# A change to a kernel

A Trainium2 kernel in Tile. Each change is traced through the code before it is run; then its result is given, and at the end why.

## The inputs

From the reference program:

~~~python
D_MODEL = 1024
BATCH = 1
SEQ = 512
DEPTH = 2
HEAD_DIM = 64
HGRN_WIDTH = D_MODEL // 4
HGRN_HEADS = HGRN_WIDTH // HEAD_DIM
HGRN_CHUNK = 64
FOURIER_WIDTH = D_MODEL // 4
FOURIER_GROUPS = FOURIER_WIDTH // HEAD_DIM
ATTN_WIDTH = D_MODEL // 2
ATTN_HEADS = ATTN_WIDTH // HEAD_DIM
MIX_WIDTH = HGRN_WIDTH + FOURIER_WIDTH + ATTN_WIDTH
DILATED_PATTERNS = ((128, 1), (512, 4), (2048, 16))
ROPE_THETA = 10000.0
D_FF = 4 * D_MODEL
RMS_EPS = 1e-6
NEG_BIG = -1e30
IN_SPLITS = (HGRN_WIDTH, HGRN_WIDTH, HGRN_WIDTH, HGRN_WIDTH, HGRN_WIDTH, FOURIER_WIDTH, ATTN_WIDTH, ATTN_WIDTH, ATTN_WIDTH)
IN_WIDTH = sum(IN_SPLITS)
SPLIT_POINTS = [sum(IN_SPLITS[:i + 1]) for i in range(len(IN_SPLITS) - 1)]
kernel_name = "hybrid_hgrn2_fnet_dilated_attn_encoder"
_drawn_inputs = setup_inputs
def setup_inputs(seed: int = 0) -> dict:
    key = jax.random.key(seed)
    ks = jax.random.split(key, 10)
    f32 = jnp.float32
    x = jax.random.normal(ks[0], (BATCH, SEQ, D_MODEL), f32)
    positions = jnp.broadcast_to(jnp.arange(SEQ, dtype=jnp.int32)[None, :], (BATCH, SEQ))
    attn_norm_w = 1.0 + 0.02 * jax.random.normal(ks[1], (DEPTH, D_MODEL), f32)
    w_in = jax.random.normal(ks[2], (DEPTH, D_MODEL, IN_WIDTH), f32) * D_MODEL ** -0.5
    hgrn_lower_bounds = 0.5 * jax.random.normal(ks[3], (DEPTH, 2, HGRN_WIDTH), f32)
    w_out = jax.random.normal(ks[4], (DEPTH, MIX_WIDTH, D_MODEL), f32) * MIX_WIDTH ** -0.5
    mlp_norm_w = 1.0 + 0.02 * jax.random.normal(ks[5], (DEPTH, D_MODEL), f32)
    w_up = jax.random.normal(ks[6], (DEPTH, D_MODEL, D_FF), f32) * D_MODEL ** -0.5
    w_down = jax.random.normal(ks[7], (DEPTH, D_FF, D_MODEL), f32) * D_FF ** -0.5
    final_norm_w = 1.0 + 0.02 * jax.random.normal(ks[8], (D_MODEL,), f32)
    return {"x": x, "positions": positions, "attn_norm_w": attn_norm_w, "w_in": w_in,
            "hgrn_lower_bounds": hgrn_lower_bounds, "w_out": w_out, "mlp_norm_w": mlp_norm_w,
            "w_up": w_up, "w_down": w_down, "final_norm_w": final_norm_w}
def setup_inputs(seed=0):
    import zlib
    import numpy as np
    out = dict(_drawn_inputs(seed))
    spreads = {}
    factors = {'attn_norm_w': 3.82, 'hgrn_lower_bounds': 5.764, 'final_norm_w': 2.994}
    for name, (base, spread) in spreads.items():
        noise = np.random.default_rng([zlib.crc32(name.encode()), seed]).standard_normal(out[name].shape)
        drawn = base * np.exp(spread * noise) if base else spread * noise
        out[name] = __import__('jax').numpy.asarray(drawn.astype(out[name].dtype))
    for name, factor in factors.items():
        out[name] = (out[name] * factor).astype(out[name].dtype)
    return out
~~~

## The kernel

This version passes the check below. Parts that the changes do not touch are left out, as marked.

~~~python
import math
from contextlib import ExitStack
import numpy as np
import concourse.bacc as bacc
import concourse.bass as bass
import concourse.tile as tile
from concourse import mybir
from concourse.bass_utils import run_bass_kernel_spmd
F32 = mybir.dt.float32
FR = mybir.dt.float32r
I32 = mybir.dt.int32
U8 = mybir.dt.uint8
AF = mybir.ActivationFunctionType
OP = mybir.AluOpType
PSUM = bass.MemoryType.PSUM
DRAM = bass.MemoryType.DRAM
D = 1024
S = 512
DEPTH = 2
DFF = 4096
P = 128
KT = D // P
EPS = 1e-6
NEG = -1e30
MAGIC = 12582912.0
NLEV = 5
COLD = 258
LN = (3.0, 3.5, 8.0)
LH = (5.0, 2.5, 2.0, 3.0, 1.0, 2.5)
LA = (5.0, 3.0, 0.8, 1.6)
LM = 2.0
HP = 400
DEEP = 2
START = "dqk{}1"
QUANT = 4
MANUAL = {mybir.EngineType.PE}
BUFS = {"gh": 9, "gm": 8, "ga": 10, "kl": 2, "th": 3, "tq": 3, "ta": 3, "rs": 6, "fss": 4, "ast": 3, "hw": 2,
        "wraw": 3, "wh": 2, "wl": 2, "xh": 1, "xl": 1, "rb": 1, "rr": 1, "pre": 2}
PBUFS = {"mm": 3, "sc": 2, "tr": 2, "pv": 1}
def _split12(a):
    a = np.asarray(a, np.float64)
    m, e = np.frexp(a)
    h = np.ldexp(np.rint(m * 4096.0), e - 12)
    l = (a - h).astype(np.float32).astype(np.float64)
    m, e = np.frexp(l)
    l = np.ldexp(np.rint(m * 4096.0), e - 12)
    return h.astype(np.float32), l.astype(np.float32)
def _constants():
    c = {}
    cf = np.zeros((P, 132), np.float32)
    cf[:, :128] = np.eye(P)
    cf[:, 128] = 1.0 / D
    cf[:64, 129] = 1.0 / 64
    cf[64:, 130] = 1.0 / 64
    inv = (10000.0 ** (-np.arange(0, 64, 2) / 64)).astype(np.float32)
    cf[:, 131] = np.tile(inv, 4)
    c["c_misc"] = cf
    u = np.arange(896)[None, :] - 384
    p = np.arange(P)[:, None]
    d = np.abs(u - p)
    cnt = (d <= 64).astype(int) + ((d % 4 == 0) & (d <= 256)) + (d % 16 == 0)
    lnc = np.full((P, 896), NEG, np.float32)
    lnc[cnt > 0] = np.log(cnt[cnt > 0].astype(np.float64)).astype(np.float32)
    c["c_lnc"] = lnc
    sel = np.zeros((P, 4, P), np.float32)
    for ch in range(4):
        for f in range(32):
            sel[32 * ch + f, ch, f::32] = 1.0
    c["c_sel"] = sel
    m = np.zeros((P, NLEV, 32), np.float32)
    s = (np.arange(P) % 32)[:, None]
    t = np.arange(32)[None, :]
    for lv in range(NLEV):
        b = 1 << lv
        m[:, lv] = (s // (2 * b) == t // (2 * b)) & (s // b != t // b)
    c["c_mask"] = m
    k = np.arange(64)
    ang = 2 * np.pi * (np.outer(k, k) % 64) / 64
    d1 = np.zeros((P, 2, P))
    for g in range(2):
        d1[64 * g:64 * g + 64, 0, 64 * g:64 * g + 64] = np.cos(ang) / 8.0
        d1[64 * g:64 * g + 64, 1, 64 * g:64 * g + 64] = np.sin(ang) / 8.0
    c["c_d1"] = np.stack(_split12(d1))
    tt = np.arange(S)
    sidx = np.arange(COLD)
    ang = 2 * np.pi * (np.outer(tt, sidx) % S) / S
    c2 = np.stack([np.cos(ang), np.sin(ang)]) / math.sqrt(S)
    c2 = c2.reshape(2, 4, P, COLD).transpose(0, 2, 1, 3)
    h, l = _split12(c2)
    c["c_d2"] = np.ascontiguousarray(np.stack([h[0], l[0], h[1], l[1]]).reshape(4, P, 4 * COLD))
    return c
def _inv2pi_parts():
    num = 159154943091895335768883763372514362034459645740456448747667344058896797634226535
    den = 10 ** len(str(num))
    out, tot = [], 0
    for sh in (14, 12, 12, 12, 12):
        num <<= sh
        q = num // den
        num -= q * den
        tot += sh
        out.append(float(q) * 2.0 ** (-tot))
    return out
class Trunk:
    def __init__(self, ctx, tc, t):
        self.tc, self.nc, self.t = tc, tc.nc, t
        pool = lambda name, bufs, **kw: ctx.enter_context(tc.tile_pool(name=name, bufs=bufs, **kw))
        self.cp = pool("cp", 1)
        self.ps = pool("ps", 1, space=PSUM)
        self.dr = pool("dr", 2, space=DRAM)
        self.clk = 0.0
        self.evt = {}
        self.wlist = self.weight_order()
        self.wnext = []
        self.fresh = []
        with tc.manual_schedule(engines=MANUAL):
            self.run()
    def mm(self, out, a, b, **kw):
        n = 1
        for d in out.shape[1:]:
            n *= d
        rate = 2400.0 if b.dtype == FR else 600.0 * 128.0 / max(32, out.shape[0])
        self.clk += max(n / rate, 0.026)
        self.nc.tensor.matmul(out, a, b, **kw)
    def tp(self, out, a, ident):
        self.clk += 0.107
        self.nc.tensor.transpose(out, a, ident)
    def weave(self, streams):
        live = [[g, 0.0] for g in streams]
        while live:
            while self.fresh:
                live.insert(0, [self.fresh.pop(), 0.0])
            times = [self.evt.get(w, 1e9) if isinstance(w, str) else w for _, w in live]
            i = next((i for i, w in enumerate(times) if w <= self.clk), None)
            if i is None:
                i = min(range(len(live)), key=lambda j: times[j])
                assert times[i] < 1e9, [w for _, w in live]
                self.clk = times[i]
            try:
                live[i][1] = next(live[i][0])
            except StopIteration:
                live.pop(i)
    def psum(self, tag, name):
        return self.ps.tile([P, 512], F32, tag=tag, name=name, bufs=PBUFS[tag])
    def buf(self, tag, shape, name, dt=F32):
        return self.cp.tile(shape, dt, tag=tag, name=name, bufs=BUFS[tag])
    def xk(self, k):
        return self.x[k // 2][:, k % 2, :]
    def setup(self):
        nc, cp, t = self.nc, self.cp, self.t
        self.one = cp.tile([P, 1], F32, name="one")
        nc.vector.memset(self.one, 1.0)
        self.preload(AF.Exp, self.one)
        self.nw = cp.tile([P, 2, DEPTH, KT], F32, name="nw")
        nc.sync.dma_start(self.nw, t["nw"])
        lbp = cp.tile([P, DEPTH, 4], F32, name="lbp")
        nc.sync.dma_start(lbp, t["lb"])
        self.lower_bounds(lbp)
        self.new_x("in")
        for k in range(KT):
            nc.sync.dma_start(self.xk(k), t["x"][:, k, :])
            if k == 0:
                self.prefetch()
        self.misc = cp.tile([P, 132], F32, name="misc")
        nc.sync.dma_start(self.misc, t["c_misc"])
        self.ident = self.misc[:, 0:128]
    def preload(self, func, src):
        nc = self.nc
        self.nc.scalar.activation(self.buf("pre", [P, 1], f"pre{len(self.wlist)}_{func.name}"), src, func)
    def setup_mixers(self):
        nc, cp, t = self.nc, self.cp, self.t
        self.lnc = cp.tile([P, 896], F32, name="lnc")
        self.mask = cp.tile([P, NLEV, 32], U8, name="mask")
        pos_i = self.buf("tq", [P, P], "pos_i", I32)
        for c in range(4):
            nc.sync.dma_start(pos_i[32 * c:32 * c + 32], t["pos"][c:c + 1, :].to_broadcast([32, P]))
        mf = self.buf("tq", [P, NLEV, 32], "mask_f")
        nc.sync.dma_start(mf, t["c_mask"])
        sel = self.buf("ga", [P, 4, P], "sel")
        nc.sync.dma_start(sel, t["c_sel"])
        nc.sync.dma_start(self.lnc, t["c_lnc"])
        nc.vector.tensor_copy(self.mask, mf)
        self.rope_args = (pos_i, sel)
    def new_x(self, name):
        self.x = [self.buf("gh", [P, 2, S], f"x_{name}{i}") for i in range(KT // 2)]
    def lower_bounds(self, lbp):
        nc, cp = self.nc, self.cp
        m = cp.tile([P, 4], F32, name="lbm")
        e = cp.tile([P, DEPTH, 4], F32, name="lbe")
        r = cp.tile([P, 4], F32, name="lbr")
        self.lb = cp.tile([P, DEPTH, 4], F32, name="lbv")
        self.oml = cp.tile([P, DEPTH, 4], F32, name="oml")
        nc.vector.tensor_tensor(m, lbp[:, 0], lbp[:, 1], op=OP.max)
        nc.vector.tensor_tensor(e, lbp, m[:, None, :].to_broadcast([P, DEPTH, 4]), op=OP.subtract)
        nc.scalar.activation(e, e, AF.Exp)
        nc.vector.tensor_tensor(r, e[:, 0], e[:, 1], op=OP.add)
        nc.vector.reciprocal(r, r)
        nc.vector.tensor_tensor(e, e, r[:, None, :].to_broadcast([P, DEPTH, 4]), op=OP.mult)
        nc.vector.tensor_tensor(self.lb[:, 0], e[:, 0], e[:, 0], op=OP.subtract)
        nc.vector.tensor_tensor(self.lb[:, 1], e[:, 0], e[:, 1], op=OP.add)
        nc.vector.tensor_tensor(self.lb[:, 1], self.lb[:, 1], e[:, 0], op=OP.subtract)
        nc.vector.tensor_scalar(self.oml, self.lb, -1.0, 1.0, op0=OP.mult, op1=OP.add)
    def rope_tables(self, pos_i, sel):
        nc, cp = self.nc, self.cp
        v = nc.vector
        tl = self.buf("ga", [P, 8, P], "rope_t")
        ang, acc, prod, rnd, a2 = (tl[:, i, :] for i in range(5))
        trig = tl[:, 5:7, :]
        a1 = self.buf("ga", [P, P], "rope_a1", FR)
        v.tensor_copy(ang, pos_i)
        v.tensor_scalar(ang, ang, self.misc[:, 131:132], None, op0=OP.mult)
        v.tensor_copy(a1, ang)
        a1 = a1.bitcast(F32)
        v.tensor_tensor(a2, ang, a1, op=OP.subtract)
        c = _inv2pi_parts()
        v.tensor_scalar(acc, a1, c[4], None, op0=OP.mult)
        for a, k in ((a2, 3), (a1, 3), (a2, 2)):
            v.scalar_tensor_tensor(acc, a, c[k], acc, op0=OP.mult, op1=OP.add)
        for a, k in ((a1, 2), (a2, 1), (a1, 1), (a2, 0), (a1, 0)):
            v.tensor_scalar(prod, a, c[k], None, op0=OP.mult)
            v.tensor_scalar(rnd, prod, MAGIC, MAGIC, op0=OP.add, op1=OP.subtract)
            v.tensor_tensor(prod, prod, rnd, op=OP.subtract)
            v.tensor_tensor(acc, acc, prod, op=OP.add)
        rope = self.buf("ga", [P, 2, S], "rope")
        self.rope = self.dr.tile([P, 2, S], F32, tag="drope", name="drope", bufs=1)
        for i, off in enumerate((0.25, 0.0)):
            if off:
                v.tensor_scalar(prod, acc, off, None, op0=OP.add)
            else:
                v.tensor_copy(prod, acc)
            for _ in range(2):
                v.tensor_scalar(rnd, prod, MAGIC, MAGIC, op0=OP.add, op1=OP.subtract)
                v.tensor_tensor(prod, prod, rnd, op=OP.subtract)
            tr = trig[:, i, :]
            nc.scalar.activation(tr, prod, AF.Sin, scale=2.0 * math.pi)
            ps = self.psum("tr", f"rope_ps{i}")
            for ch in range(4):
                self.mm(ps[:, ch * P:(ch + 1) * P], sel[:, ch, :], tr, start=True, stop=True)
            nc.scalar.activation(rope[:, i, :], ps, AF.Copy)
        nc.scalar.dma_start(self.rope, rope)
    def weight_order(self):
        w, o = self.t, []
        for l in range(DEPTH):
            for i in (4, 0, 1, 5, 2, 3, 6, 7, 8, 9, 10, 11, 12, 13, 18, 19, 14, 15, 16, 17, 20, 21, 22, 23):
                o.append((w["w_in"][l, i], f"in{l}_{i}"))
            for i in range(2):
                o.append((i, f"fc{l}_{i}"))
            for m in range(KT):
                o.append((w["w_out"][l, m], f"wo{l}_{m}"))
            for hf in range(2):
                for f in range(16):
                    o.append((w["w_up"][l, 16 * hf + f], f"up{l}_{16 * hf + f}"))
                if l < DEPTH - 1:
                    for m in range(KT):
                        for c in range(2):
                            o.append((w["w_dn"][hf, m, c], f"dn{l}_{hf}{m}{c}"))
                else:
                    for q in range(4):
                        for c in range(4):
                            o.append((w["w_dt"][hf, q, c], f"dt{l}_{hf}{q}{c}"))
        return o
    def prefetch(self):
        nc = self.nc
        if not self.wlist:
            return
        src, name = self.wlist.pop(0)
        h = self.buf("wh", [P, 1032], f"wh_{name}", FR)
        l = self.buf("wl", [P, 1032], f"wl_{name}", FR)
        if isinstance(src, int):
            nc.gpsimd.dma_start(h, self.t["c_d2"][2 * src])
            nc.gpsimd.dma_start(l, self.t["c_d2"][2 * src + 1])
        else:
            raw = self.buf("wraw", [P, 1024], f"wr_{name}")
            nc.sync.dma_start(raw, src)
            nc.scalar.activation(h[:, :1024], raw, AF.Copy)
            nc.vector.tensor_tensor(l[:, :1024], raw, h[:, :1024].bitcast(F32), op=OP.subtract)
        self.wnext.append((name, h, l))
    def weights(self, name, ahead=True):
        if not self.wnext:
            self.prefetch()
        n, h, l = self.wnext.pop(0)
        assert n == name, (n, name)
        if ahead and not self.wnext:
            self.prefetch()
        return h, l
    def mac3(self, out, triples, start, stop, by_tile=False):
        if by_tile:
            for i, tr in enumerate(triples):
                yield from self.mac3(out, [tr], start and i == 0, stop and i == len(triples) - 1)
                yield 0.0
            return
        seq = [(ah, bh) for ah, al, bh, bl in triples]
        seq += [(ah, bl) for ah, al, bh, bl in triples]
        seq += [(al, bh) for ah, al, bh, bl in triples]
        for i, (a, b) in enumerate(seq):
            self.mm(out, a, b, start=start and i == 0, stop=stop and i == len(seq) - 1, skip_group_check=True)
            if i % QUANT == QUANT - 1:
                yield 0.0
    def rsqrt_small(self, ps, n, name):
        nc = self.nc
        v = nc.vector
        m = self.buf("rs", [P, 8], f"m_{name}")[:, :n]
        s = self.buf("rs", [P, 8], f"s_{name}")[:, :n]
        y = self.buf("rs", [P, 8], f"y_{name}")[:, :n]
        v.tensor_scalar(m, ps, EPS, None, op0=OP.add)
        nc.scalar.activation(s, m, AF.Sqrt)
        v.reciprocal(y, s)
        v.tensor_tensor(s, y, y, op=OP.mult)
        v.tensor_tensor(s, s, m, op=OP.mult)
        v.tensor_scalar(s, s, -0.5, 1.5, op0=OP.mult, op1=OP.add)
# ... lines 310 to 332 left out
    def norm_stats(self, which, layer):
# ... lines 334 to 336 left out
        ps = self.psum("tr", f"nps{which}{layer}")
        for it in range(4):
            self.mm(ps[:, it:it + 1], acc[:, it * P:(it + 1) * P], self.misc[:, 128:129], start=True, stop=True)
        with self.tc.high_priority():
            rcol = self.rsqrt_small(ps[:, 0:4], 4, f"n{which}{layer}")
            if which == 0:
# ... lines 343 to 345 left out
        for it in range(4):
            self.mm(ps2[:, it * P:(it + 1) * P], rcol[:, it:it + 1].to_broadcast([P, P]), self.ident,
                    start=True, stop=True)
        rb = self.buf("rb", [P, S], f"rb{which}{layer}")
        nc.scalar.activation(rb, ps2, AF.Copy)
        self.rcol, self.rb = rcol, rb
        self.evt[f"rb{which}{layer}"] = self.clk
    def proj_T(self, name, by_tile=False, tag="mm"):
        h, l = self.weights(name)
        ps = self.psum(tag, f"mm_{name}")
        yield from self.mac3(ps, [(h[:, k * P:(k + 1) * P], l[:, k * P:(k + 1) * P], self.xh[:, k, :], self.xl[:, k, :])
                                  for k in range(KT)], True, True, by_tile)
        return ps
    def proj_tok(self, names, name, xh, xl, evac, tags=("mm", "mm")):
        n = len(tags)
        ps = [self.psum(tag, f"mt_{name}{i}") for i, tag in enumerate(tags)]
# ... lines 362 to 371 left out
    def hgrn_proj(self, layer, p):
        nc = self.nc
        v = nc.vector
        tags = (("mm", "mm", "mm"), ("sc", "sc", "pv"))[p]
        zq = yield from self.proj_T(f"in{layer}_{4 + p}", p == 0, tags[0])
        zz = []
        self.fresh.append(self.hgrn_gates(layer, p, zq, zz))
        for j in range(2):
            zz.append((yield from self.proj_T(f"in{layer}_{2 * p + j}", False, tags[1 + j])))
        self.evt[f"zp{layer}{p}"] = self.clk
    def hgrn_gates(self, layer, p, zq, zz):
# ... lines 383 to 385 left out
        yield f"zp{layer}{p}"
        with self.tc.high_priority(offset=HP):
            qn = self.buf("th", [P, S], f"hqn{layer}{p}")
            v.tensor_tensor(qn, zq, self.rb, op=OP.mult)
# ... lines 390 to 415 left out
    def hgrn_pad(self, lv, k):
        for lo in (0, 64):
            half = lambda z: z[lo:lo + 64].rearrange("p j s -> p (j s)").rearrange("p (n e b) -> p n e b", e=2, b=1 << lv)[:, :, lo // 64, :]
            self.nc.scalar.activation(half(self.kp[lv]), half(k), AF.Copy)
    def hgrn_values(self, layer):
        nc = self.nc
        self.hv = self.buf("gm", [P, 4, 256], f"hv{layer}")
        self.gs = self.buf("gm", [P, 2, S], f"gs{layer}")
        def ev(it, ps):
            nc.scalar.activation(self.hv[:, it, :], ps, AF.Copy, scale=self.rcol[:, it:it + 1])
        yield from self.proj_tok([f"in{layer}_6", f"in{layer}_7"], f"hi{layer}",
                                 lambda k: self.xh[:, k, :], lambda k: self.xl[:, k, :], ev)
        self.evt[f"hv{layer}"] = self.clk + 1.0
    def hgrn_gate(self, layer, p):
        nc = self.nc
        v = nc.vector
        zg = yield from self.proj_T(f"in{layer}_{8 + p}")
        gn = self.buf("th", [P, S], f"hgn{layer}{p}")
        v.tensor_tensor(gn, zg, self.rb, op=OP.mult)
        sg = self.buf("th", [P, S], f"hgs{layer}{p}")
        nc.scalar.activation(sg, gn, AF.Sigmoid)
        v.tensor_tensor(self.gs[:, p, :], gn, sg, op=OP.mult)
        self.evt[f"hg{layer}{p}"] = self.clk + 1.0
    def hgrn_levels(self, layer, p):
# ... lines 440 to 448 left out
        def groups(ps, kk, qq):
            for j in range(2):
                for it in range(4):
                    for g in range(4):
                        c0 = it * P + g * 32
                        cc = j * 128 + it * 32
                        mm(ps[32 * g:32 * g + 32, cc:cc + 32], kk[:, j, c0:c0 + 32], qq[:, j, c0:c0 + 32],
                           start=True, stop=True, skip_group_check=True)
        ps = self.psum(tag, f"hd{layer}{p}")
        groups(ps, k, qq)
        nc.scalar.activation(wt.rearrange("p a b c -> p (a b c)"), ps[:, 0:256], AF.Copy)
        yield 0.0
        at = f.rearrange("p j (a b) -> p j a b", b=P)
        hb = None
        blk = 1
        for lv in range(7):
# ... lines 465 to 467 left out
            elif blk == 32:
                hb = [self.psum(tag, f"hb{layer}{p}{j}") for j in range(2)]
                for j in range(2):
                    for it in range(4):
                        for w in range(2):
                            c0 = it * P + 64 * w
                            cs = slice(c0, c0 + 64)
                            mm(hb[j][64 * w:64 * w + 32, cs], k[0:64, j, c0:c0 + 32], q[0:64, j, cs], start=True, stop=True, skip_group_check=True)
                            mm(hb[j][64 * w + 32:64 * w + 64, cs], k[64:128, j, c0 + 32:c0 + 64], q[64:128, j, cs], start=True, stop=True, skip_group_check=True)
            else:
                for j in range(2):
                    for it in range(4):
                        c0, c1, c2 = it * P, it * P + 64, it * P + 128
                        mm(hb[j][0:64, c1:c2], k[0:64, j, c0:c1], q[0:64, j, c1:c2], start=True, stop=True, skip_group_check=True)
                        mm(hb[j][64:128, c0:c1], k[64:128, j, c1:c2], q[64:128, j, c0:c1], start=True, stop=True, skip_group_check=True)
                for j in range(2):
                    nc.scalar.activation(at[:, j].rearrange("p a b -> p (a b)"), hb[j], AF.Copy)
            nb = S // blk
            te = tot.rearrange("p (n e) -> p n e", e=2)
            if lv > 0:
# ... lines 488 to 491 left out
                te = tot.rearrange("p (n e) -> p n e", e=2)
            with self.tc.high_priority(offset=HP):
                for z, odd, lo in ((k, 0, 0), (k, 1, 64), (q, 1, 0), (q, 0, 64)):
                    zv = z[lo:lo + 64].rearrange("p j s -> p (j s)").rearrange("p (n e b) -> p n e b", e=2, b=blk)
# ... lines 496 to 523 left out
        ps = self.psum(("tr", "sc")[p], f"hs{layer}{p}")
        pss = ps.rearrange("p (j a c) -> p j a c", j=2, a=4)
        for j in range(2):
            h = 2 * p + j
            for a in range(3):
                for dr in range(2):
                    lo = 64 * dr
                    mm(pss[lo:lo + 64, j, a + dr, :], kt[:, j, a + dr, lo:lo + 64], self.hv[:, a + dr, 64 * h:64 * h + 64],
                       start=True, stop=True, skip_group_check=True)
        v.tensor_copy(st[0:64, :, 1, :], pss[0:64, :, 0, :])
        v.tensor_copy(st[64:128, :, 2, :], pss[64:128, :, 3, :])
# ... lines 535 to 541 left out
        yield self.clk + LH[3]
        po = self.psum("pv", f"ho{layer}{p}")
        for it in range(4):
            ss = slice(it * P, (it + 1) * P)
            for j in range(2):
                h = 2 * p + j
                mm(po[64 * j:64 * j + 64, ss], self.hv[:, it, 64 * h:64 * h + 64], at[:, j, it, :],
                   start=it == 0, stop=False, skip_group_check=True)
            for j in range(2):
                mm(po[64 * j:64 * j + 64, ss], st[:, j, it, :], q[:, j, ss], start=False, stop=it == 3, skip_group_check=True)
        sq = self.buf("ta", [P, S], f"hsq{layer}{p}")
        nc.scalar.activation(sq, po, AF.Square)
        yield self.clk + LH[4]
        pn = self.psum(("tr", "sc")[p], f"hn{layer}{p}")
        for it in range(4):
            mm(pn[:, 2 * it:2 * it + 2], sq[:, it * P:(it + 1) * P], self.misc[:, 129:131], start=True, stop=True)
        r = self.rsqrt_small(pn[:, 0:8], 8, f"h{layer}{p}")
        yield self.clk + LH[5]
        yield f"hg{layer}{p}"
        pb = self.psum(("tr", "sc")[p], f"hbc{layer}{p}")
        for it in range(4):
            for j in range(2):
                mm(pb[64 * j:64 * j + 64, it * P:(it + 1) * P], r[:, 2 * it + j:2 * it + j + 1].to_broadcast([P, 64]), self.ident,
                   start=True, stop=True, skip_group_check=True)
        rg = self.buf("ta", [P, S], f"hrg{layer}{p}")
        v.tensor_tensor(rg, self.gs[:, p, :], pb, op=OP.mult)
        og = self.buf("ta", [P, S], f"hog{layer}{p}")
        v.tensor_tensor(og, rg, po, op=OP.mult)
        self.mix_in(layer, p, og)
        self.evt[f"ho{layer}{p}"] = self.clk
    def mix_in(self, layer, k, val):
        m = self.buf("gm", [P, 2, S], f"mix{layer}{k}", FR)
        self.nc.scalar.activation(m[:, 0, :], val, AF.Copy)
        self.nc.vector.tensor_tensor(m[:, 1, :], val, m[:, 0, :].bitcast(F32), op=OP.subtract)
        self.mix[k] = m
        self.evt[f"mix{layer}{k}"] = self.clk + LM
    def rope_scale(self, layer):
        nc = self.nc
        self.rr = self.buf("rr", [P, 2, S], f"rr{layer}")
        nc.scalar.dma_start(self.rr, self.rope)
        for i in range(2):
            nc.gpsimd.tensor_tensor(self.rr[:, i, :], self.rr[:, i, :], self.rb, op=OP.mult)
    def attn_qk(self, layer, g, which):
        nc = self.nc
        v = nc.vector
        base = 10 + 4 * g + 2 * which
        p1 = yield from self.proj_T(f"in{layer}_{base}")
        p2 = yield from self.proj_T(f"in{layer}_{base + 1}")
        cos, sin = self.rr[:, 0, :], self.rr[:, 1, :]
        sc = 0.125 if which == 0 else 1.0
        hh = self.buf("ga", [P, 2, S], f"qkh{which}{layer}{g}", FR)
        ll = self.buf("ga", [P, 2, S], f"qkl{which}{layer}{g}", FR)
        dd = self.dr.tile([4, 192, S], F32, tag=f"d{which}", name=f"d{which}{layer}{g}")
        dl = self.dr.tile([4, 64, S], F32, tag="dl", name=f"dl{layer}{g}") if which else None
        for i, (a, b, op) in enumerate(((p1, p2, OP.subtract), (p2, p1, OP.add))):
            ta = self.buf("tq", [P, S], f"ra{which}{layer}{g}{i}")
            tb = self.buf("tq", [P, S], f"rb{which}{layer}{g}{i}")
            v.tensor_tensor(ta, a, cos, op=OP.mult)
            v.tensor_tensor(tb, b, sin, op=OP.mult)
            v.tensor_tensor(ta, ta, tb, op=op)
            nc.scalar.activation(hh[:, i, :], ta, AF.Copy, scale=sc)
            v.scalar_tensor_tensor(ll[:, i, :], ta, sc, hh[:, i, :].bitcast(F32), op0=OP.mult, op1=OP.subtract)
        hs, ls = (b.bitcast(F32).rearrange("p i t -> p (i t)") for b in (hh, ll))
        row = lambda d, a: d[:, a:a + 64, :].rearrange("h (r i) t -> h r (i t)", i=2)
        for a, b in (((64, hs), (128, ls), (0, ls)) if which == 0 else ((0, hs), (64, hs))):
            nc.sync.dma_start(row(dd, a), b)
        if which:
            nc.sync.dma_start(row(dl, 0), ls)
        return dd, dl
    def attn_proj(self, layer, g):
        nc = self.nc
        dq = yield from self.attn_qk(layer, g, 0)
        dk = yield from self.attn_qk(layer, g, 1)
        self.dqk[g] = (dq[0], dk[0], dk[1])
        self.evt[f"dqk{layer}{g}"] = self.clk + 4.0
        va = self.buf("ga", [P, 4, 256], f"va{layer}{g}")
        def ev(it, ps):
            nc.scalar.activation(va[:, it, :], ps, AF.Copy, scale=self.rcol[:, it:it + 1])
        yield from self.proj_tok([f"in{layer}_{18 + 2 * g}", f"in{layer}_{19 + 2 * g}"], f"cv{layer}{g}",
                                 lambda k: self.xh[:, k, :], lambda k: self.xl[:, k, :], ev)
        self.va[g] = va
        self.evt[f"va{layer}{g}"] = self.clk + 1.0
    def attn_load(self, layer, g, pr):
        nc = self.nc
        if pr:
            yield f"qk{layer}{g}0"
        yield f"dqk{layer}{g}"
        hs = slice(2 * pr, 2 * pr + 2)
        qs = self.buf("ga", [P, 2, S], f"qs{layer}{g}{pr}", FR)
        ks = self.buf("ga", [P, 2, S], f"ks{layer}{g}{pr}", FR)
        kl = self.buf("kl", [P, S], f"kl{layer}{g}{pr}", FR)
        dq, dk, dl = self.dqk[g]
        dq2 = dq[hs].rearrange("a r t -> (a r) t")
        nc.gpsimd.dma_start(qs, bass.AP(tensor=dq2.tensor, offset=dq2.offset + 64 * S, ap=[[S, P], [P * S, 2], [1, S]]))
        nc.gpsimd.dma_start(ks, dk[hs, 0:P, :].rearrange("a r t -> r a t"))
        nc.gpsimd.dma_start(kl, dl[hs].rearrange("a r t -> (a r) t"))
        self.qk[g, pr] = (qs, ks, kl)
        self.evt[f"qk{layer}{g}{pr}"] = max(self.clk, self.evt[f"dqk{layer}{g}"]) + LA[0]
    def attn_heads(self, layer):
        nc = self.nc
        v, mm = nc.vector, self.mm
        tiles = [(g, pr, it, j) for g in range(2) for pr in range(2) for it in range(4) for j in range(2)]
        n = len(tiles)
        sc_t, ready, pts, po = {}, {}, {}, {}
        def score(i):
            g, pr, it, j = tiles[i]
            qs, ks, kl = self.qk[g, pr]
            ss = slice(it * P, (it + 1) * P)
            nm = f"{layer}{g}{pr}{j}{it}"
            lo = slice(64 * j, 64 * j + 64)
            sc = self.psum("sc", f"sc{nm}")
            mm(sc, qs[:, j, ss], ks[:, j, :], start=True, stop=False)
            mm(sc, qs[lo, j, ss], kl[lo], start=False, stop=True)
            tt = self.buf("ta", [P, S], f"at{nm}")
            st4 = self.buf("ast", [P, 4], f"ast{nm}")
            v.tensor_tensor_reduce(tt, sc, self.lnc[:, 384 - it * P:384 - it * P + S], 1.0, -3e38, OP.add, OP.max, st4[:, 0:1])
            v.tensor_scalar(st4[:, 1:2], st4[:, 0:1], -1.0, None, op0=OP.mult)
            nc.scalar.activation(tt, tt, AF.Exp, bias=st4[:, 1:2], accum_out=st4[:, 2:3])
            v.reciprocal(st4[:, 3:4], st4[:, 2:3])
            v.tensor_scalar(tt, tt, st4[:, 3:4], None, op0=OP.mult)
            sc_t[i] = tt
            ready[i] = self.clk + LA[1]
        def turn(i):
            g, pr, it, j = tiles[i]
            if j == 0:
                pts[i // 2] = self.buf("ga", [P, 2, 4, P], f"pt{layer}{g}{pr}{it}")
            pt, tt = pts[i // 2], sc_t.pop(i)
            tr = self.psum("tr", f"at_tr{layer}{g}{pr}{j}{it}")
            for jt in range(4):
                self.tp(tr[:, jt * P:(jt + 1) * P], tt[:, jt * P:(jt + 1) * P], self.ident)
            nc.scalar.activation(pt[:, j], tr.rearrange("p (a b) -> p a b", b=P), AF.Copy)
            ready["t", i] = self.clk + LA[2]
        def value(i):
            g, pr, it, _ = tiles[i]
            ss = slice(it * P, (it + 1) * P)
            if it == 0:
                po[g, pr] = self.psum("pv", f"ao{layer}{g}{pr}")
            o, pt, va = po[g, pr], pts.pop(i // 2), self.va[g]
            for jt in range(4):
                for j in range(2):
                    hh = 2 * pr + j
                    mm(o[64 * j:64 * j + 64, ss], va[:, jt, 64 * hh:64 * hh + 64], pt[:, j, jt, :],
                       start=it == 0 and jt == 0, stop=jt == 3, skip_group_check=True)
            if it == 3:
                self.mix_in(layer, 4 + 2 * g + pr, o)
# ... lines 687 to 689 left out
        while vi < n // 2:
# ... lines 691 to 698 left out
            if si < n and si - ti < DEEP and (si // 2 - vi) < 3:
                g, pr, it, j = tiles[si]
                w = 0.0
                if it == 0 and j == 0:
                    w = max(self.evt.get(f"{e}", never) for e in (f"qk{layer}{g}{pr}", f"va{layer}{g}", START.format(layer)))
                if w < never:
                    pick.append((w, 0))
            if not pick:
                yield f"qk{layer}{g}{pr}"
                yield f"va{layer}{g}"
                yield START.format(layer)
                continue
            now = [c for w, c in pick if w <= self.clk]
# ... lines 712 to 727 left out
                    if g == 0:
                        self.fresh.append(self.attn_load(layer, 1, pr))
            yield 0.0
    def fourier(self, layer):
        nc, t = self.nc, self.t
        v = nc.vector
        us = []
        d1 = self.buf("tq", [P, 2, 256], f"d1{layer}", FR)
        nc.gpsimd.dma_start(d1, t["c_d1"].rearrange("h p a b -> p h (a b)"))
        for p in range(2):
            pu = yield from self.proj_T(f"in{layer}_{22 + p}")
            u = self.buf("gh", [P, 2, S], f"fu{layer}{p}", FR)
            nc.scalar.activation(u[:, 0, :], pu, AF.Copy)
            v.tensor_tensor(u[:, 1, :], pu, u[:, 0, :].bitcast(F32), op=OP.subtract)
            us.append(u)
        yield self.clk + 1.5
        ab = []
        for it in range(4):
            ps = self.psum("mm", f"f1{layer}{it}")
            ss = slice(it * P, (it + 1) * P)
            for p in range(2):
                yield from self.mac3(ps[:, p * 256:(p + 1) * 256], [(us[p][:, 0, ss], us[p][:, 1, ss], d1[:, 0, :], d1[:, 1, :])], p == 0, True)
            tm = self.buf("th", [P, S], f"ft{layer}{it}")
            nc.scalar.activation(tm, ps, AF.Copy, scale=self.rcol[:, it:it + 1])
            a = self.buf("gh", [P, 2, 2, 256], f"fab{layer}{it}", FR)
            nc.scalar.activation(a[:, 0].rearrange("p a b -> p (a b)"), tm, AF.Copy)
            v.tensor_tensor(a[:, 1].rearrange("p a b -> p (a b)"), tm, a[:, 0].rearrange("p a b -> p (a b)").bitcast(F32), op=OP.subtract)
            ab.append(a)
            yield 0.0
        yield self.clk + 2.5
        pq = [[None, None], [None, None]]
        for i in range(2):
            ch, cl = self.weights(f"fc{layer}_{i}")
            for p in range(2):
                ps = self.psum("mm", f"f2{layer}{p}{i}")
                yield from self.mac3(ps[:, 0:COLD], [(ab[it][:, 0, p, i * P:(i + 1) * P], ab[it][:, 1, p, i * P:(i + 1) * P],
                                                     ch[:, it * COLD:(it + 1) * COLD], cl[:, it * COLD:(it + 1) * COLD]) for it in range(4)], True, True)
                pq[p][i] = ps
                if i == 1:
                    qq = self.buf("th", [P, S], f"fq{layer}{p}")
                    nc.scalar.activation(qq[:, 0:257], pq[p][1][:, 0:257], AF.Copy)
                    yy = self.buf("th", [P, S], f"fy{layer}{p}")
                    v.tensor_tensor(yy[:, 0:257], pq[p][0][:, 0:257], qq[:, 0:257], op=OP.subtract)
                    v.tensor_tensor(yy[:, 511:256:-1], pq[p][0][:, 1:256], qq[:, 1:256], op=OP.add)
                    self.mix_in(layer, 2 + p, yy)
                    yield self.clk + (1.5 if p == 0 else 0.0)
    def side(self, layer):
        yield f"ho{layer}0"
        yield f"ho{layer}1"
        self.fresh.append(self.attn_load(layer, 0, 0))
        self.fresh.append(self.attn_load(layer, 0, 1))
        yield from self.attn_heads(layer)
    def main(self, layer):
        nc = self.nc
        self.mix = [None] * 8
        self.dqk, self.qk, self.va = {}, {}, {}
        self.kp = [self.buf("ga", [P, 2, S], f"kp{layer}{lv}") for lv in range(NLEV)]
        for lv in range(NLEV):
            nc.gpsimd.memset(self.kp[lv], 0.0)
        self.norm_operands(0, layer)
        self.fresh.append(self.norm_stats(0, layer))
        if layer == 0:
            self.setup_mixers()
        yield from self.hgrn_proj(layer, 0)
        yield from self.hgrn_proj(layer, 1)
        yield from self.hgrn_values(layer)
        yield from self.hgrn_gate(layer, 0)
        yield from self.hgrn_gate(layer, 1)
        if layer == 0:
            with self.tc.issue_after(self.late.ins):
                self.rope_tables(*self.rope_args)
        self.rope_scale(layer)
        yield from self.attn_proj(layer, 0)
        yield from self.attn_proj(layer, 1)
        yield from self.fourier(layer)
        yield from self.out_proj(layer)
        yield from self.mlp(layer)
    def out_mac(self, ps, h, l, ks):
        return self.mac3(ps, [(h[:, k * P:(k + 1) * P], l[:, k * P:(k + 1) * P], self.mix[k][:, 0, :], self.mix[k][:, 1, :])
                              for k in ks], 0 in ks, KT - 1 in ks)
    def out_proj(self, layer):
        nc = self.nc
        src = self.t["x"] if layer == 0 else self.spill
        self.new_x(f"a{layer}")
        part = []
        for m in range(KT):
            if m == 0:
                for i in range(2):
                    h, l = self.weights(f"wo{layer}_{i}", i == 0)
                    ps = self.psum("mm", f"mo{layer}{i}")
                    yield from self.out_mac(ps, h, l, (0, 1, 2, 3, 4, 5))
                    part.append((h, l, ps))
                for k in (6, 7):
                    yield f"mix{layer}{k}"
                    yield from self.out_mac(part[0][2], *part[0][:2], (k,))
                self.prefetch()
                ps = part[0][2]
            elif m == 1:
                h, l, ps = part[1]
                yield from self.out_mac(ps, h, l, (6, 7))
            else:
                h, l = self.weights(f"wo{layer}_{m}")
                ps = self.psum("mm", f"mo{layer}{m}")
                yield from self.out_mac(ps, h, l, range(KT))
            xo = self.buf("tq", [P, S], f"xo{layer}{m}")
            nc.sync.dma_start(xo, src[:, m, :])
            nc.vector.tensor_tensor(self.xk(m), xo, ps, op=OP.add)
    def mlp_act(self, layer, f, ps):
        nc = self.nc
        r = self.buf("ta", [P, S], f"mr{layer}{f}")
        nc.vector.scalar_tensor_tensor(r, ps, 0.0, self.rb, op0=OP.max, op1=OP.mult)
        a = self.buf("ga" if f % 16 < 10 else "gm", [P, 2, S], f"ma{layer}{f}", FR)
        nc.scalar.activation(r, r, AF.Square)
        nc.scalar.activation(a[:, 0, :], r, AF.Copy)
        nc.vector.tensor_tensor(a[:, 1, :], r, a[:, 0, :].bitcast(F32), op=OP.subtract)
        return a
    def mlp(self, layer):
        nc = self.nc
        last = layer == DEPTH - 1
        self.norm_operands(1, layer)
        self.fresh.append(self.norm_stats(1, layer))
        if last:
            self.xt = [self.buf("gh", [P, D], f"xtok{it}") for it in range(4)]
            self.fresh.append(self.x_tok())
        for half in range(2):
            a, ps = [], []
            for f in range(16):
                ps.append((yield from self.proj_T(f"up{layer}_{half * 16 + f}", half == 0 and f == 0)))
                if half == 0 and f < 2:
                    continue
                yield f"rb1{layer}"
                while ps:
                    a.append(self.mlp_act(layer, half * 16 + len(a), ps.pop(0)))
# ... lines 861 to 869 left out
                    def ev(it, ps, q=q):
                        cs = slice(q * 256, (q + 1) * 256)
                        d = self.xt[it][:, cs]
                        nc.vector.tensor_tensor(d, d, ps, op=OP.add)
                        if half == 1:
                            st = ss[it]
                            o = xo[it][:, cs]
                            nc.scalar.activation(o, d, AF.Square, accum_out=st[:, q:q + 1])
                            if q == 3:
                                r = self.final_scale(it, st)
                            nc.vector.tensor_tensor(o, d, fw[:, cs], op=OP.mult)
                            if 0 < q < 3:
                                nc.vector.tensor_tensor(st[:, q:q + 1], st[:, q:q + 1], st[:, q - 1:q], op=OP.add)
                            if q == 3:
                                nc.scalar.activation(xo[it][:, 0:512], xo[it][:, 0:512], AF.Copy, scale=r)
                                nc.sync.dma_start(self.t["out"][it * P:(it + 1) * P, 0:512], xo[it][:, 0:512])
                                nc.vector.tensor_scalar(xo[it][:, 512:], xo[it][:, 512:], r, None, op0=OP.mult)
                                nc.sync.dma_start(self.t["out"][it * P:(it + 1) * P, 512:], xo[it][:, 512:])
# ... lines 888 to 898 left out
    def x_tok(self):
        nc = self.nc
        yield self.clk + 20.0
        for it in range(4):
            for hf in range(2):
                ps = self.psum("tr", f"xt{it}{hf}")
                for k in range(4):
                    self.tp(ps[:, k * P:(k + 1) * P], self.xk(4 * hf + k)[:, it * P:(it + 1) * P], self.ident)
                nc.vector.tensor_copy(self.xt[it][:, hf * 512:(hf + 1) * 512], ps)
                yield self.clk + 4.0
        self.evt["xtok"] = self.clk
    def final_scale(self, it, st):
        v = self.nc.vector
        m, s, y, e = (st[:, i:i + 1] for i in (4, 5, 6, 7))
        v.tensor_tensor(s, st[:, 2:3], st[:, 3:4], op=OP.add)
        v.tensor_scalar(m, s, 1.0 / D, EPS, op0=OP.mult, op1=OP.add)
        self.nc.scalar.activation(s, m, AF.Sqrt)
        v.reciprocal(y, s)
        v.tensor_tensor(e, y, y, op=OP.mult)
        v.tensor_tensor(e, e, m, op=OP.mult)
        v.tensor_scalar(e, e, -0.5, 1.5, op0=OP.mult, op1=OP.add)
        v.tensor_tensor(y, y, e, op=OP.mult)
        return y
    def run(self):
        self.setup()
        for layer in range(DEPTH):
            self.weave([self.hgrn_levels(layer, 0), self.hgrn_levels(layer, 1), self.side(layer), self.main(layer)])
            if layer + 1 < DEPTH:
                self.spill = self.dr.tile([P, KT, S], F32, tag="spill", name=f"spill{layer}", bufs=1)
                for k in range(KT // 2):
                    self.nc.gpsimd.dma_start(self.spill[:, 2 * k:2 * k + 2, :], self.x[k])
def _layout(x, positions, attn_norm_w, w_in, hgrn_lower_bounds, w_out, mlp_norm_w, w_up, w_down, final_norm_w):
    a = {}
    cc = np.ascontiguousarray
    a["x"] = cc(np.asarray(x).reshape(S, KT, P).transpose(2, 1, 0))
    a["pos"] = cc(np.asarray(positions).reshape(4, P))
    nw = np.stack([np.asarray(attn_norm_w), np.asarray(mlp_norm_w)])
    a["nw"] = cc(nw.reshape(2, DEPTH, KT, P).transpose(3, 0, 1, 2))
    a["fw"] = cc(np.asarray(final_norm_w).reshape(1, D))
    lb = np.asarray(hgrn_lower_bounds).reshape(DEPTH, 2, 4, 64)
    a["lb"] = cc(lb.transpose(1, 3, 0, 2).reshape(P, DEPTH, 4))
    def chunk_T(w, cols):
        k = w.shape[0] // P
        return w[:, cols].reshape(k, P, len(cols)).transpose(1, 0, 2).reshape(P, -1)
    def chunk_tok(w, cols, k0):
        return chunk_T(w[k0 * P:(k0 + 4) * P], cols)
    w_in = np.asarray(w_in)
    r = np.arange
    aq, ai, azf, azb, ag, bu, cq, ck, cv = 0, 256, 512, 768, 1024, 1280, 1536, 2048, 2560
    out = np.empty((DEPTH, 24, P, 1024), np.float32)
    for l in range(DEPTH):
        w = w_in[l]
        ch = []
        for h in range(4):
            ch.append(chunk_T(w, np.concatenate([azf + 64 * h + r(64), azb + 64 * h + r(64)])))
        for p in range(2):
            ch.append(chunk_T(w, aq + P * p + r(P)))
        for c in range(2):
            ch.append(chunk_tok(w, ai + r(256), 4 * c))
        for p in range(2):
            ch.append(chunk_T(w, ag + P * p + r(P)))
        for g in range(2):
            for b in (cq, ck):
                for hf in range(2):
                    cols = np.concatenate([b + 64 * (4 * g + h) + 32 * hf + r(32) for h in range(4)])
                    ch.append(chunk_T(w, cols))
        for g in range(2):
            for c in range(2):
                ch.append(chunk_tok(w, cv + 256 * g + r(256), 4 * c))
        for p in range(2):
            ch.append(chunk_T(w, bu + P * p + r(P)))
        for i, c in enumerate(ch):
            out[l, i] = c
    a["w_in"] = out
    w_out = np.asarray(w_out)
    a["w_out"] = cc(w_out.reshape(DEPTH, KT, P, KT, P).transpose(0, 3, 2, 1, 4).reshape(DEPTH, KT, P, 1024))
    w_up = np.asarray(w_up)
    a["w_up"] = cc(w_up.reshape(DEPTH, KT, P, 32, P).transpose(0, 3, 2, 1, 4).reshape(DEPTH, 32, P, 1024))
    w_down = np.asarray(w_down)
    a["w_dn"] = cc(w_down[0].reshape(2, 2, 8, P, KT, P).transpose(0, 4, 1, 3, 2, 5).reshape(2, KT, 2, P, 1024))
    a["w_dt"] = cc(w_down[1].reshape(2, 4, 4, P, 4, 256).transpose(0, 4, 1, 3, 2, 5).reshape(2, 4, 4, P, 1024))
    a.update(_constants())
    return a
def build(arrays):
    nc = bacc.Bacc("TRN2", target_bir_lowering=False, num_devices=1)
    t = {}
    for name, a in arrays.items():
        t[name] = nc.dram_tensor(f"in_{name}", a.shape, mybir.dt.from_np(a.dtype), kind="ExternalInput").ap()
    t["out"] = nc.dram_tensor("out_0", (S, D), F32, kind="ExternalOutput").ap()
    with tile.TileContext(nc) as tc:
        with ExitStack() as ctx:
            Trunk(ctx, tc, t)
    return nc
def kernel(**inputs):
    arrays = _layout(**inputs)
    nc = build(arrays)
    r = run_bass_kernel_spmd(nc, [{f"in_{k}": v for k, v in arrays.items()}], core_ids=[0])
    return np.asarray(r.results[0]["out_0"]).reshape(1, S, D)
~~~

## The check

Each version is built for the chip and then run in the instruction-level simulator with its race detector on. The run must end, and the outputs must be finite and agree with the reference within bounds. A version can fail by a data race, a semaphore race, a deadlock, NaN or inf, wrong values, a read of memory that it has not written, or a refusal by the build. The simulator fills memory that was never written with NaN and refuses most reads of bytes that still belong to an earlier tile. Tile gives a tile its slot at its first write; tiles of one tag take their slots in the order in which the code first writes them, while other ready work may be reordered; a deadlock over slots is found when the kernel is built. The race detector takes semaphore waits and drains, with what follows from them, as order. Queue order serves between TensorE's matmuls and transposes, except in the row-tile case below; on another engine it does not order a compute instruction's write after an earlier compute instruction's read, whatever the distance. It also counts as data races, when nothing orders them, two engines on one PSUM bank and 32-partition quadrant, reads included; two matmuls from different row tiles of one tiling mode into one bank and quadrant; and two Pool instructions in which different Q7 cores both read or both write the same 16 partitions, the cores being counted from each operand's start partition. A wait on an engine's compute instruction covers its earlier compute instructions. Most reads of SBUF or PSUM bytes last written under another tensor's name are refused, padding included.

## Change 1, to the kernel above

~~~diff
--- before.py
+++ after.py
@@ -31,7 +31,7 @@
 LM = 2.0
 HP = 400
 DEEP = 2
-START = "dqk{}1"
+START = "ho{}1"
 QUANT = 4
 MANUAL = {mybir.EngineType.PE}
 BUFS = {"gh": 9, "gm": 8, "ga": 10, "kl": 2, "th": 3, "tq": 3, "ta": 3, "rs": 6, "fss": 4, "ast": 3, "hw": 2,
@@ -240,7 +240,7 @@
     def weight_order(self):
         w, o = self.t, []
         for l in range(DEPTH):
-            for i in (4, 0, 1, 5, 2, 3, 6, 7, 8, 9, 10, 11, 12, 13, 18, 19, 14, 15, 16, 17, 20, 21, 22, 23):
+            for i in (4, 0, 1, 5, 2, 3, 6, 7, 18, 19, 20, 21, 8, 9, 10, 11, 12, 13, 14, 15, 16, 17, 22, 23):
                 o.append((w["w_in"][l, i], f"in{l}_{i}"))
             for i in range(2):
                 o.append((i, f"fc{l}_{i}"))
@@ -609,11 +609,12 @@
             nc.sync.dma_start(row(dl, 0), ls)
         return dd, dl
     def attn_proj(self, layer, g):
-        nc = self.nc
         dq = yield from self.attn_qk(layer, g, 0)
         dk = yield from self.attn_qk(layer, g, 1)
         self.dqk[g] = (dq[0], dk[0], dk[1])
         self.evt[f"dqk{layer}{g}"] = self.clk + 4.0
+    def attn_values(self, layer, g):
+        nc = self.nc
         va = self.buf("ga", [P, 4, 256], f"va{layer}{g}")
         def ev(it, ps):
             nc.scalar.activation(va[:, it, :], ps, AF.Copy, scale=self.rcol[:, it:it + 1])
@@ -791,6 +792,8 @@
         yield from self.hgrn_proj(layer, 0)
         yield from self.hgrn_proj(layer, 1)
         yield from self.hgrn_values(layer)
+        yield from self.attn_values(layer, 0)
+        yield from self.attn_values(layer, 1)
         yield from self.hgrn_gate(layer, 0)
         yield from self.hgrn_gate(layer, 1)
         if layer == 0:
~~~

### Trace

1. Hunks in order.
- `START = "ho{}1"`: alters the event that gates the first score of each (g, pr) in `attn_heads`; no buffer.
- `weight_order`: chunks 18, 19, 20, 21 move ahead of 8, 9; touches the order of tags wraw, wh, wl.
- `attn_proj` split: the value projection becomes `attn_values`; tag "ga" tile `va` [P, 4, 256], PSUM "mm" through `proj_tok`, reads `rcol`, `xh`, `xl`.
- `main`: both `attn_values` calls now come after `hgrn_values` and before `hgrn_gate`, `rope_tables`, `attn_proj`.

2. Weight order. Does `assert n == name` hold? New consumption in `main`: 4,0,1; 5,2,3; 6,7; `18 + 2g`, `19 + 2g` gives 18,19 and 20,21; gates 8,9; `base = 10 + 4g + 2*which` gives 10,11,12,13 and 14,15,16,17; fourier 22,23. The list matches entry for entry. The body of `proj_tok` is left out.

3. `rcol`. `attn_values` reads `self.rcol` right after `hgrn_values`, which reads it the same way. The "rs" ring of 6 holds it no longer than before, since `fourier` is still its last reader. Closed.

4. START. `side` runs `yield f"ho{layer}0"` and `yield f"ho{layer}1"` before `attn_heads`, so "ho1" is already set and the gate is void. The remaining gates are `qk{g}{pr}` and `va{g}`. `attn_load` yields on `dqk{layer}{g}` before reading `self.dqk[g]`, and `score` needs `qk`, so no dictionary read precedes its write. Group 0 heads may now start before `attn_proj(layer, 1)` is traced.

5. Size of "ga". `va` is 4×256×4 = 4096 bytes per partition, as `kp` at 2×512×4; the tag still has 10 slots. No space change, only lifetimes move.

6. "ga" occupancy, layer 0, in order of first write. `kp0..kp4` by `nc.gpsimd.memset`: 5. `sel` by DMA in `setup_mixers`: 6; it is read only in `rope_tables`. New: `va0`: 7, `va1`: 8; they are read only in `value()` and released after it. Then `rope_tables`: `rope_t` written by `v.tensor_copy(ang, pos_i)`: 9; `rope_a1` by `v.tensor_copy(a1, ang)`: 10. `rope` is first written by `nc.scalar.activation(rope[:, i, :], ps, AF.Copy)`: the 11th. Before the change this point stood at 9.

7. Which slot frees for `rope`? `rope_a1` has its last read at `(a1, 0)` in `v.tensor_scalar(prod, a, c[k], ...)`, before the Sin and the `sel` matmuls. It releases without waiting on `rope`, so `rope` takes that slot. After the rope DMA, `sel`, `rope_t`, `rope` release: live are 5 kp and 2 va, 7.

8. `attn_proj(0, 0)`: `qkh0`, `qkl0`: 9; `qkh1`, `qkl1`: 11 if all live. The first pair releases after `nc.sync.dma_start(row(dd, a), b)`, which needs nothing further from TensorE, so the second pair waits only on DMA. Group 1 behaves alike. The `kp` readers and any other "ga" tiles in `hgrn_levels` are in left-out lines.

9. After `ho0`, `ho1` all `kp` readers are traced. Live for group 0: va0, va1 (2), `qs`, `ks` for pr 0 and 1 (4): 6. `pt`: `(si // 2 - vi) < 3` bounds it at 3: 9. If `attn_qk` for g=1 is interleaved, `qkh`/`qkl` add 2: 11, briefly up to 13. Is that a cycle? A `qkh` write waits for a slot; `pt` of an earlier pair releases after `value`, a matmul traced later on the manually ordered TensorE queue. Between them may sit `proj_T` matmuls needing an "mm" slot (3 bufs). `p1`, `p2` are freed by `v.tensor_tensor(ta, a, cos...)` and `v.tensor_tensor(tb, b, sin...)` for i = 1, with "tq" at 3 slots: ta0, tb0, ta1 fill it, tb0 frees after the subtract, tb1 takes it. So `p1`, `p2` drain even while `hh` is blocked. The next which's `p1`, `p2` then cannot drain until `ta0` frees, but they use 2 of 3 "mm" slots.

10. The tight case: both blocked and a further projection pair on TensorE ahead of `value`. With steady state, 6 + pts ≤ 3 = 9 leaves one slot for `hh`, and `ll` blocked holds `hh`. A `turn` traced after `ll` needing a new `pt` must follow `ll` in tag order; the freeing `value` of the oldest `pt` needs its turns, already allocated, and the TensorE work before it. A later `turn` with j=0 holds one of 2 "tr" slots; a second blocked transpose pair ahead of `value` would stall, yet the bound of 3 places `value` early. `attn_load(layer, 1, pr)` follows `dqk1`, when the group-0 `qs`/`ks` pair is finished.

11. Timing. `main` is longer by two projections before `dqk0`, so `ho0`/`ho1` fall earlier relative to it and `kp` is more likely free during steps 8 and 9. The selection lines of `attn_heads` are left out.

12. Weighing. No new operand, no manual semaphore, no read before a write: races, NaN and wrong values have no source in the diff. The only candidate is a slot deadlock on "ga", possible at steps 6, 8 and 9, and no printed line makes it certain. The riskiest access is the first write of `rope` as 11th tile, closed by the last read of `a1` at `(a1, 0)`. The forecast is a narrow pass, with a build-time deadlock second.

Verdict before the run: it passes the check (chance of passing: 57 in 100).

### Result

The version deadlocked.

~~~text
DeadlockException: Deadlock detected!
Tile wh_in0_8_1471 (needed by I-1475, InstActivation from kernel.py::274) is waiting for a slot of tag 'wh' of pool 'cp' (bufs=2); all of that tag's slots are held by wh_in0_20_1270, wh_in0_21_1375.
Tile wr_in0_11_1695 (needed by I-1696, InstDMACopy from kernel.py::273) is waiting for a slot of tag 'wraw' of pool 'cp' (bufs=3); all of that tag's slots are held by wr_in0_10_1582, wr_in0_8_1473, wr_in0_9_1546.
Tile ho01_1444 (needed by I-1445, InstMatmult from kernel.py::123) is waiting for a slot of tag 'pv' of pool 'ps' (bufs=1); all of that tag's slots are held by ho00_1185.
If the tiles on a line above must be live at the same time, raise bufs= for their tag or give some of them another tag.
  line 997, in kernel: nc = build(arrays)
  line 991, in build: with tile.TileContext(nc) as tc:
~~~

## Trying a fix

Tag `pv` has one slot. `ho01` waits for it while `ho00` holds it. The last reader of `ho00` is the `og` multiply, traced after `yield f"hg{layer}{p}"`, so after `hgrn_gate(layer, 0)`. The change put both `attn_values` calls, with chunks 18 to 21, before the gates. `ho01_1444` was therefore traced before `wh_in0_8_1471`, the gate's weights. On the manually ordered TensorE queue the blocked matmul I-1445 stops the value work behind it, so `wh_in0_20` and `wh_in0_21` stay held, and the prefetched chunks 8, 9 and 10 fill `wraw`. The gate must be queued before `ho01`. Calling the values after both gates, still before the query and key projections, supplies this in both layers; a second `pv` slot would need another PSUM bank, and all eight are used.

~~~diff
--- before.py
+++ after.py
@@ -241,5 +241,5 @@
         w, o = self.t, []
         for l in range(DEPTH):
-            for i in (4, 0, 1, 5, 2, 3, 6, 7, 18, 19, 20, 21, 8, 9, 10, 11, 12, 13, 14, 15, 16, 17, 22, 23):
+            for i in (4, 0, 1, 5, 2, 3, 6, 7, 8, 9, 18, 19, 20, 21, 10, 11, 12, 13, 14, 15, 16, 17, 22, 23):
                 o.append((w["w_in"][l, i], f"in{l}_{i}"))
             for i in range(2):
@@ -793,8 +793,8 @@
         yield from self.hgrn_proj(layer, 1)
         yield from self.hgrn_values(layer)
+        yield from self.hgrn_gate(layer, 0)
+        yield from self.hgrn_gate(layer, 1)
         yield from self.attn_values(layer, 0)
         yield from self.attn_values(layer, 1)
-        yield from self.hgrn_gate(layer, 0)
-        yield from self.hgrn_gate(layer, 1)
         if layer == 0:
             with self.tc.issue_after(self.late.ins):
~~~

The gates again follow `hgrn_values` directly, as in the passing kernel, so `ho00` can finish before `ho01` is queued. Weight order and calls agree: 8, 9, then 18 to 21, then 10. The first deadlock may have hidden one on `ga`: two `va`, four `qs`/`ks` and three `pt` make nine of ten slots, while group 1 still needs `qkh` and `qkl`. A `value` queued soon after should free one. That overlap, with the left-out selection lines, is the main risk; a pass is likelier. Chance of passing: 69 in 100.

The patched version passed the check.

The pass confirms that the new order ends the deadlock and that `ga` holds; the patched version was not run on a chip. It cures the fault, giving up only the values' place ahead of the gates. The body of `proj_tok` is left out, so that value matmuls stood behind I-1445 is inferred from the message, which shows `wh_in0_20` and `wh_in0_21` still held. "The gate must be queued before `ho01`" is incomplete: the `pn` and `pb` matmuls of p=0 must be too. Only `self.clk` timing ensures that; a `yield f"ho{layer}0"` before `po` for p=1, untried, would guard it.

## Why change 1 failed

The rule that decides the case: on a TensorE queue fixed by `tc.manual_schedule(engines=MANUAL)`, a matmul that waits for a PSUM slot must not stand ahead of a matmul that the slot's release needs. The slot rule comes from the check's description and the message, the order from the code.

The same `po` lines stand in the original kernel. The earlier gate likely protected them there, by `self.clk` timing alone, since no printed line guards that allocation.

On a chip. The build stops while the instructions are being ordered, so no program exists and nothing reaches a chip.

The trace in hindsight. No step visited the tag "pv" or asked what the later `hgrn_gate` delays. Step 12 said "The only candidate is a slot deadlock on "ga"", assuming that only "ga" lifetimes had moved. Step 2 listed 18 to 21 ahead of 8 and 9 but only checked the assert.

Step 11 does not follow from its premise: "`ho0`/`ho1` fall earlier relative to it". Both events wait on `hg`, which the moved calls delay by as much as `dqk0`, so they can gain only where `hgrn_levels`, not the gate, held them back.

The counts of steps 5 to 7 recount correctly over the printed tiles (4096 bytes, `rope` as 11th tile, 7 live). The message names no "ga" tile, and the patched version, which still writes both `va` tiles before `rope_tables` and keeps the new `START`, passed.

To carry over. When a change delays a producer in a kernel with a manually fixed TensorE order, list every tile held while waiting for that producer, single-slot PSUM tags first. Then check whether another stream's first matmul into the same tag can be traced ahead of the delayed matmuls.
